# Transformer block chain with mixer, memory, feed-forward and dilated attention stages

A Trainium2 kernel in Tile, and a series of changes to it. Each change is traced through the code, then its result is given.

The kernel runs five stages over 512 rows of width 1024, and nearly every fp32 product is built from a high and a low F32R part (`mm3`, `qk`, `pv`). Weights arrive by DMA in units of at most 1056 columns in `wraw` and are split by ScalarE and VectorE into `whi` and `wlo`. In `mixer` and `dilated` a `Feeder` interleaves generators for scores, transposes and outputs with the projections that make later heads. Matmuls accumulate in one-bank PSUM tiles shared by tag, and ScalarE and VectorE read them out to SBUF. The scheduler orders instructions by the tracked reads and writes of each tile and gives a tile its slot at its first write.

## The inputs

The reference program's inputs, by name, type and shape:

~~~text
x: float32 [1, 512, 1024]
mem: float32 [1, 256, 1024]
g_mix_pre: float32 [1, 1024]
w_in: float32 [1, 1024, 3080]
b_fgate: float32 [1, 8]
rel_bias: float32 [1, 8, 192]
g_fox_out: float32 [1, 512]
g_chunk_out: float32 [1, 512]
w_out: float32 [1, 1024, 1024]
g_mix_post: float32 [1, 1024]
g_mem_pre: float32 [1, 1024]
g_mem_kv: float32 [1, 1024]
w_mem_q: float32 [1, 1024, 1024]
w_mem_kv: float32 [1, 1024, 2048]
w_mem_o: float32 [1, 1024, 1024]
g_mem_post: float32 [1, 1024]
g_ffn_pre: float32 [1, 1024]
w_gate_up: float32 [1, 1024, 5632]
w_down: float32 [1, 2816, 1024]
g_ffn_post: float32 [1, 1024]
mixer_norm_2: float32 [1, 1024]
ffn_norm_2: float32 [1, 1024]
attn_w_in_2: float32 [1, 1024, 4608]
attn_q_gain_2: float32 [1, 3, 64]
attn_k_gain_2: float32 [1, 3, 64]
attn_w_out_2: float32 [1, 512, 1024]
conv_w_in_2: float32 [0, 1024, 2048]
conv_b_in_2: float32 [0, 2048]
conv_dw_w_2: float32 [0, 31, 1024]
conv_dw_b_2: float32 [0, 1024]
conv_ln_g_2: float32 [0, 1024]
conv_ln_b_2: float32 [0, 1024]
conv_w_out_2: float32 [0, 1024, 1024]
conv_b_out_2: float32 [0, 1024]
hgrn_w_in_2: float32 [0, 1024, 4096]
hgrn_lb_logits_2: float32 [1, 1024]
hgrn_norm_g_2: float32 [0, 1024]
hgrn_w_out_2: float32 [0, 1024, 1024]
ffn_w_up_2: float32 [1, 1024, 5632]
ffn_conv_w_2: float32 [1, 3, 5632]
ffn_conv_b_2: float32 [1, 5632]
ffn_w_down_2: float32 [1, 2816, 1024]
~~~

## The kernel

This version passes the check below. Parts that the changes do not touch are left out, as marked.

~~~python
from contextlib import ExitStack
import concourse.bass as bass
import concourse.tile as tile
from concourse import mybir
F32 = mybir.dt.float32
F32R = mybir.dt.float32r
AF = mybir.ActivationFunctionType
ALU = mybir.AluOpType
AX = mybir.AxisListType.X
PSUM = bass.MemoryType.PSUM
DRAM = bass.MemoryType.DRAM
S, D, FF, M = 512, 1024, 2816, 256
NT = S // 128
KD = D // 128
NFF = FF // 128
EPS = 1e-6
NEG = -1e30
BIG = 3.0e38
TABLES = "natural_log_exp_and_others"
C_ID, C_CAUS, C_TRI, C_BAND, C_RES, C_END = 0, 128, 256, 768, 1024, 1152
UNIT = 1056
RATE, RATE1 = 1.0, 1.0
SKEW = 1
RATE2, DELAY = 0.4, 12
ORDER = (1, 4, 4)
class Pair:
    def __init__(self, hi, lo):
        self.hi, self.lo = hi, lo
    def __getitem__(self, key):
        return Pair(self.hi[key], self.lo[key])
class Feeder:
    def __init__(self):
        self.work, self.due = [], 0.0
    def add(self, *generators):
        self.work.extend(generators)
    def step(self, rate=1.0):
        self.due += rate
        while self.due >= 1.0:
            self.due -= 1.0
            if not self.one():
                self.due = 0.0
    def one(self):
        while self.work:
            try:
                next(self.work[0])
                return True
            except StopIteration:
                self.work.pop(0)
        return False
    def drain(self, keep=0):
        while len(self.work) > keep:
            self.one()
class Ahead:
    def __init__(self, makers, ahead):
        self.makers, self.ahead, self.ready = list(makers), ahead, []
    def get(self):
        while self.makers and len(self.ready) <= self.ahead:
            self.ready.append(self.makers.pop(0)())
        return self.ready.pop(0)
class Kernel:
    def __init__(self, tc, args, out):
        self.tc, self.nc, self.a, self.out = tc, tc.nc, args, out
    def mm3(self, ps, lhs, rhs, first, last):
        mm = self.nc.tensor.matmul
        mm(ps, lhs.hi, rhs.hi, start=first, stop=False)
        mm(ps, lhs.hi, rhs.lo, start=False, stop=False)
        mm(ps, lhs.lo, rhs.hi, start=False, stop=last)
    def split(self, pair, src):
        self.nc.scalar.activation(pair.hi, src, AF.Copy)
        self.nc.vector.tensor_sub(pair.lo, src, pair.hi.bitcast(F32))
    def split_scaled(self, pair, src, scale):
        self.nc.scalar.activation(pair.hi, src, AF.Copy, scale=scale)
        self.nc.vector.scalar_tensor_tensor(
            pair.lo, src, scale, pair.hi.bitcast(F32), op0=ALU.mult, op1=ALU.subtract
        )
    def weights(self, parts, kt, n, pools=None):
        nc = self.nc
        raw = self.wraw.tile([128, UNIT], F32, tag="wr", name="wr")
        ph, pl = pools or (self.whi, self.wlo)
        hi = ph.tile([128, UNIT], F32R, tag="wh", name="wh")
        lo = pl.tile([128, UNIT], F32R, tag="wl", name="wl")
        view = lambda t: t[:, : kt * n].rearrange("p (k n) -> p k n", k=kt)
        for c, w, src in parts:
            nc.sync.dma_start(view(raw)[:, :, c : c + w], src)
        self.split(Pair(hi[:, : kt * n], lo[:, : kt * n]), raw[:, : kt * n])
        return Pair(view(hi), view(lo))
    def wcols(self, name, c0, n=128, k0=0, kt=KD, pools=None):
        src = self.a[name].rearrange("(k p) n -> p k n", p=128)[:, k0 : k0 + kt, c0 : c0 + n]
        return self.weights([(0, n, src)], kt, n, pools)
    def rstd(self, ss, n, k=1, more=None):
        nc = self.nc
        r = self.tiny.tile([128, 4 * k], F32, tag=f"r{k}", name="r")
        v, y0, t, y = (r[:, i * k : (i + 1) * k] for i in range(4))
        if more is None:
            nc.vector.tensor_scalar(v, ss, 1.0 / n, EPS, op0=ALU.mult, op1=ALU.add)
        else:
            nc.vector.tensor_scalar(v, ss, more, EPS, op0=ALU.add, op1=ALU.add)
        nc.scalar.activation(t, v, AF.Ln)
        nc.scalar.activation(y0, t, AF.Exp, scale=-0.5)
        nc.vector.tensor_mul(t, y0, y0)
        nc.vector.tensor_mul(t, t, v)
        nc.vector.tensor_scalar(t, t, -0.5, 1.5, op0=ALU.mult, op1=ALU.add)
        nc.vector.tensor_mul(y, y0, t)
        return y
    def square(self, x, ss, n=0):
        self.nc.scalar.activation(self.junk[n], x, AF.Square, scale=D**-0.5, accum_out=ss)
    def parts(self, name):
        return self.tiny.tile([128, NT, 2], F32, tag=name, name=name, bufs=2)
    def gain(self, name):
        g = self.gpool.tile([128, D], F32, tag="g", name="g")
        self.nc.gpsimd.dma_start(g, self.a[name].to_broadcast([128, D]))
        return g
    def turn(self, x, g, y, hT, t):
        nc = self.nc
        for q in range(2):
            xs = self.xpool.tile([128, 512], F32, tag="xs", name="xs")
            c = slice(512 * q, 512 * q + 512)
            nc.vector.scalar_tensor_tensor(xs, x[:, c], y, g[:, c], op0=ALU.mult, op1=ALU.mult)
            ps = self.bank("t", (128, 4, 128))
            for k in range(4):
                nc.tensor.transpose(ps[:, k, :], xs[:, k * 128 : k * 128 + 128], self.ident)
            self.split(hT[:, 4 * q : 4 * q + 4, t * 128 : (t + 1) * 128], ps)
    def pre(self, x, g, hT, t):
        ss = self.tiny.tile([128, 2], F32, tag="ss", name="ss")
        for c in range(2):
            self.square(x[:, c * 512 : (c + 1) * 512], ss[:, c : c + 1])
        self.turn(x, g, self.rstd(ss[:, 0:1], 1, more=ss[:, 1:2]), hT, t)
    def next_stage(self, hT, gn, res, ss):
        nc, sx = self.nc, ss if res is None else self.parts("sx")
        def add(t):
            y = self.rstd(ss[:, t, 0:1], 1, more=ss[:, t, 1:2])
            for c in range(2):
                h = slice(512 * c, 512 * c + 512)
                nc.vector.scalar_tensor_tensor(
                    self.x[:, t, h], self.gained(t)[:, h], y, res(t)[:, h], op0=ALU.mult, op1=ALU.add
                )
                self.square(self.x[:, t, h], sx[:, t, c : c + 1], 1)
        def turn(t):
            y = self.rstd(sx[:, t, 0:1], 1, more=sx[:, t, 1:2])
            self.turn(self.x[:, t, :], gn, y, hT, t)
# ... lines 141 to 145 left out
    def bank(self, tag="mm", shape=(128, 512)):
        return self.psum[tag].tile(list(shape), F32, tag=tag, name=tag)
    def lin_t(self, w, hT, ps, n0=0, n1=S):
        for k in range(KD):
            self.mm3(ps[:, n0:n1], w[:, k, :], hT[:, k, n0:n1], k == 0, k == KD - 1)
    def out_proj(self, lhs, kt, name, row0, evac, last=8, pools=None, at=None, between=None, halves=(0, 1)):
        for c in halves:
            acc = [self.bank() for _ in range(NT)]
# ... lines 154 to 165 left out
            for t in range(NT):
                for k0, w in ws:
                    block(t, k0, w)
                evac(c, t, acc[t])
    def stack_q(self, q1, q2, ps, i, scale):
        nc = self.nc
        own, oth = (slice(0, 64), slice(64, 128))[:: 1 if i == 0 else -1]
        scale = scale if isinstance(scale, float) else scale[own]
        nc.scalar.activation(q1[own], ps[own], AF.Copy, scale=scale)
        nc.scalar.activation(q2[oth], ps[own], AF.Copy, scale=scale)
        nc.vector.scalar_tensor_tensor(
            q2[own], ps[own], scale, q1[own].bitcast(F32), op0=ALU.mult, op1=ALU.subtract
        )
        nc.gpsimd.tensor_scalar(
            q1[oth], q2[own].bitcast(F32), 1.0, 1.0, op0=ALU.mult, op1=ALU.mult
        )
    def stack_k(self, kk, ps, i, scale):
        nc = self.nc
        own, oth = (slice(0, 64), slice(64, 128))[:: 1 if i == 0 else -1]
        scale = scale if isinstance(scale, float) else scale[own]
        nc.scalar.activation(kk[own], ps[own], AF.Copy, scale=scale)
        nc.vector.scalar_tensor_tensor(
            kk[oth], ps[own], scale, kk[own].bitcast(F32), op0=ALU.mult, op1=ALU.subtract
        )
    def qk(self, dst, q1, q2, kk, c0, c1):
        self.nc.tensor.matmul(dst, q1, kk[:, c0:c1], start=True, stop=False)
        self.nc.tensor.matmul(dst, q2, kk[:, c0:c1], start=False, stop=True)
    def pv(self, dst, v, pt, first, last):
        self.nc.tensor.matmul(dst, v, pt.hi, start=first, stop=False)
        self.nc.tensor.matmul(dst, v, pt.lo, start=False, stop=last)
    def merge(self, pool, acc, o, i, r=1):
        nc = self.nc
        rows = slice(64 * i, 64 * i + 64)
        t = pool.tile([128, S], F32, tag="tmp", name="tmp")
# ... lines 200 to 205 left out
    def normed(self, kt=KD):
        return Pair(
            self.hpool.tile([128, kt, S], F32R, tag="hh", name="hh"),
            self.hpool.tile([128, kt, S], F32R, tag="hl", name="hl"),
        )
    def run(self, stop=99):
        with ExitStack() as ctx:
            tc, nc = self.tc, self.nc
            pool = lambda name, bufs, **kw: ctx.enter_context(
                tc.tile_pool(name=name, bufs=bufs, **kw)
            )
            self.const = pool("const", 1)
            self.tiny = pool("tiny", 8)
            self.wraw, self.whi, self.wlo = pool("wraw", 3), pool("whi", 4), pool("wlo", 4)
            self.hpool = pool("hpool", 1)
            self.dram = pool("dram", 1, space=DRAM)
            self.pstack = ExitStack()
            ctx.callback(lambda: self.pstack.close())
            self.c = self.const.tile([128, C_END], F32, name="c")
            nc.scalar.dma_start(self.c, self.a["consts"])
            self.junk = [
                self.const.tile([128, 512], mybir.dt.bfloat16, name=f"junk{n}") for n in range(2)
            ]
            self.ident = self.c[:, C_ID : C_ID + 128]
            self.ones = self.const.tile([128, 2], F32, name="ones")
            nc.vector.memset(self.ones, 1.0)
            nc.scalar.preload_act_table_set(TABLES)
            for n, stage in enumerate((self.mixer, self.memory, self.ffn1, self.dilated, self.ffn2)):
                if n < stop:
                    with ExitStack() as self.stage:
                        stage(ctx)
            if stop < 5 and stop != 1:
                for t in range(NT):
                    nc.sync.dma_start(self.out[t * 128 : (t + 1) * 128, :], self.x[:, t, :])
    def right(self, name, bufs, stack=None):
        return (stack or self.stage).enter_context(
            self.tc.tile_pool(name=name, bufs=bufs, side="right", reuse_waits="tile")
        )
    def use_banks(self, **banks):
        self.pstack.close()
        self.psum = {
            tag: self.pstack.enter_context(
                self.tc.tile_pool(name=f"ps_{tag}", bufs=n, space=PSUM, reuse_waits="tile")
            )
            for tag, n in banks.items()
        }
    def norms(self, stack, xs=2):
        self.gpool = stack.enter_context(self.tc.tile_pool(name="g", bufs=2, reuse_waits="tile"))
        self.xpool = stack.enter_context(self.tc.tile_pool(name="xs", bufs=xs, reuse_waits="tile"))
    def mixer(self, ctx):
        tc, nc, a, const = self.tc, self.nc, self.a, self.const
        hT = self.normed()
        self.use_banks(mm=3, o=1, s=2, t=2)
        gcol = const.tile([128, 8], F32, name="gcol")
        bf = const.tile([128, 8], F32, name="bf")
        lf = const.tile([128, NT, 8], F32, name="lf")
        rel_d = self.dram.tile([8, 128, 640], F32, name="rel_d")
        negc_d = self.dram.tile([8, S], F32, name="negc_d")
        keep = ExitStack()
        one = self.right("one", 1, keep)
        with ExitStack() as st:
            self.norms(st)
            g = self.gain("g_mix_pre")
            xs = []
            for t in range(NT):
                x = self.xpool.tile([128, D], F32, tag="x", name="x", bufs=4)
# ... lines 272 to 275 left out
            nc.gpsimd.dma_start(gcol, a["g_out"])
            nc.gpsimd.dma_start(bf, a["b_fgate"].to_broadcast([128, 8]))
            ext = self.gpool.tile([8, 640], F32, name="ext")
            nc.gpsimd.dma_start(ext[:, 383:575], a["rel_rev"])
            nc.vector.tensor_copy(ext[:, 0:383], ext[:, 383:384].to_broadcast([8, 383]))
            nc.vector.tensor_copy(ext[:, 575:640], ext[:, 574:575].to_broadcast([8, 65]))
            nc.gpsimd.dma_start(rel_d, ext.unsqueeze(1).to_broadcast([8, 128, 640]))
        oT = Pair(one.tile([128, 8, S], F32R, name="oTh"), one.tile([128, 8, S], F32R, name="oTl"))
        rs = []
        with ExitStack() as st:
            vpool, qk, bp, pp, tp, op, sqp = (
                self.right(n, b, st)
                for n, b in (("v", 2), ("qk", 3), ("b", 2), ("p", 4), ("pt", 1), ("o", 2), ("sq", 1))
            )
            w_in = a["w_in"].rearrange("(k p) n -> p k n", p=128)
            feed = Feeder()
            cols = ((0, 512, 1024), (1544, 2056, 2568))
            order = [("v", 0, 0), ("h", 0, 0), ("h", 0, 1), ("v", 0, 1), ("h", 0, 2), ("h", 0, 3),
# ... lines 294 to 312 left out
            def values(kind, half):
# ... lines 314 to 316 left out
                v = vs[kind, half] = vpool.tile([128, NT, 4, 128], F32R, tag="v", name="v")
                for t in range(NT):
                    ps = self.bank()
                    for k in range(KD):
# ... lines 321 to 324 left out
                        if k % 2:
                            yield
                    pv = ps[:, 0:256].rearrange("p (h d) -> p h d", h=4)
                    self.split(Pair(v[:, t, :, 0:64], v[:, t, :, 64:128]), pv)
                    if gate:
                        self.log_gate(lf[:, t, :], ps[:, 256:264], bf)
                if gate:
                    self.cumulate(lf, negc_d, op)
            stacks = {}
            def heads(kind, p):
                new = [
                    [qk.tile([128, S], F32R, tag=n, name=n) for n in ("q1", "q2", "kk")]
                    for _ in range(2)
                ]
                for side in range(2):
                    w, ps = ws.get(), self.bank()
                    for k in range(KD):
                        self.mm3(ps, w[:, k, :], hT[:, k, :], k == 0, k == KD - 1)
                        yield
                    for i in range(2):
                        if side == 0:
                            self.stack_q(*new[i][:2], ps, i, 0.125)
                        else:
                            self.stack_k(new[i][2], ps, i, 1.0)
                stacks[kind, p] = new
            def bias(kind, h):
                b = bp.tile([128, S], F32, tag="b", name="b")
                if kind == 0:
                    nc.gpsimd.dma_start(b, negc_d[h : h + 1, :].to_broadcast([128, S]))
                    bd = bp.tile([128, NT, 128], F32, tag="bd", name="bd")
                    mask = self.c[:, C_CAUS : C_CAUS + 128]
                    nc.gpsimd.tensor_add(
                        bd, b.rearrange("p (i n) -> p i n", i=NT),
                        mask.unsqueeze(1).to_broadcast([128, NT, 128]),
                    )
                    return b, bd
# ... lines 361 to 367 left out
                nc.gpsimd.memset(b[0:64, 448:512], NEG)
                return b, None
            def scores(kind, p, j, out):
                q1, q2, kk = stacks[kind, p][j]
                b, bd = biases.pop((kind, 2 * p + j))
                m = self.tiny.tile([128, 4 * NT], F32, tag="m", name="m")
                for i in range(NT):
                    n, n0 = (i + 1) * 128, i * 128
                    s = self.bank("s")
                    self.qk(s[:, :n], q1[:, n0:n], q2[:, n0:n], kk, 0, n)
                    x = pp.tile([128, n], F32, tag=f"p{i}", name="p")
                    m1, m2, l, r = (m[:, 4 * i + c : 4 * i + c + 1] for c in range(4))
                    ttr = lambda c0, c1, y, start, end: nc.vector.tensor_tensor_reduce(
                        x[:, c0:c1], s[:, c0:c1], y, -1.0, start, ALU.add, ALU.min, end
                    )
                    if kind == 0:
                        if i:
                            ttr(0, n0, b[:, :n0], BIG, m1)
                        ttr(n0, n, bd[:, i, :], m1 if i else BIG, m2)
                    else:
                        ttr(0, n, b[:, S - n :], BIG, m2)
                    nc.scalar.activation(x, x, AF.Exp, bias=m2, scale=-1.0, accum_out=l)
                    nc.vector.reciprocal(r, l)
                    nc.gpsimd.tensor_scalar(x, x, r, 1.0, op0=ALU.mult, op1=ALU.mult)
                    out.append(x)
                    yield
            def turned(ps, half, tags):
                pt = Pair(*(
                    tp.tile([128, 2 + 2 * half, 256], F32R, tag=f"{n}{half}", name="pt")
                    for n in "hl"
                ))
                for i in (2 * half, 2 * half + 1):
                    tr = self.bank(tags[i % len(tags)], (128, 4, 128))
                    for j in range(i + 1):
                        nc.tensor.transpose(tr[:, j, :], ps[i][:, j * 128 : (j + 1) * 128], self.ident)
                    c = (i % 2) * 128
                    self.split(pt[:, : i + 1, c : c + 128], tr[:, : i + 1, :])
                    yield
                return pt
            def weighed(kind, p, j, acc, pt, half):
                v = vs[kind, p // 2][:, :, (2 * p + j) % 4, :]
                last = 2 * half + 1
                for i in range(last + 1):
                    c0 = 128 if i == last else 0
                    self.pv(
                        acc[:, half * 256 + c0 : half * 256 + 256], v[:, i, :],
                        pt[:, i, c0:256], i == 0, i == last,
                    )
            def outputs(kind, p, j, ps, o):
                acc = self.bank("o")
                for half in range(2):
                    pt = yield from turned(ps, half, "t")
                    weighed(kind, p, j, acc, pt, half)
                    if half == 0:
                        yield
                self.merge(op, acc, o, j)
                yield
            def finish(kind, p, o):
                if p == 0:
                    self.sq = sqp.tile([128, S], F32, tag="sq", name="sq")
                    nc.scalar.activation(self.sq, o, AF.Square)
                else:
                    s2 = op.tile([128, S], F32, tag="tmp", name="tmp")
                    nc.scalar.activation(s2, o, AF.Square)
                    nc.gpsimd.tensor_add(self.sq, self.sq, s2)
                n = 4 * kind + p
                self.split_scaled(oT[:, n, :], o, gcol[:, n : n + 1])
                if p == 3:
                    ps = self.bank("t")
# ... lines 437 to 441 left out
                    r = const.tile([128, NT], F32, name=f"rs{kind}")
                    nc.vector.tensor_copy(r, ps[:, :NT])
                    nc.vector.tensor_copy(r, self.rstd(r, 512, NT))
                    rs.append(r)
            biases = {}
            def ask(kind, h):
                if kind < 2 and (kind, h) not in biases:
                    biases[kind, h] = bias(kind, h)
            def attention(kind, p):
# ... lines 451 to 453 left out
                o = op.tile([128, S], F32, tag="o", name="o")
                yield from scores(kind, p, 0, pr[0])
                a, b = scores(kind, p, 1, pr[1]), outputs(kind, p, 0, pr[0], o)
                for _ in range(NT):
                    yield next(a)
                    yield next(b)
                yield from a
                yield from b
                yield from outputs(kind, p, 1, pr[1], o)
                finish(kind, p, o)
            kept = {}
            def scores_only(kind, p):
                kept[p] = [[], []]
                for j in range(2):
                    ask(kind, 2 * p + j)
                    yield from scores(kind, p, j, kept[p][j])
            def outputs_only(kind, ps):
                late = []
                for p in ps:
                    o = op.tile([128, S], F32, tag="o", name="o")
                    for j in range(2):
                        acc = self.bank("o" if j else "mm")
                        for half in range(2):
                            pt = yield from turned(kept[p][j], half, "ts")
                            late.append((p, j, acc, pt, half, o))
                            if len(late) > 1:
                                close(kind, *late.pop(0))
                close(kind, *late.pop(0))
            def close(kind, p, j, acc, pt, half, o):
                weighed(kind, p, j, acc, pt, half)
                if half:
                    self.merge(op, acc, o, j)
                    if j:
                        finish(kind, p, o)
            for what, kind, n in order:
                for _ in (heads if what == "h" else values)(kind, n):
                    feed.step(RATE)
                if what == "h":
                    feed.add((scores_only if kind and n > 1 else attention)(kind, n))
            feed.add(outputs_only(1, (2, 3)))
            first = self.hpool.tile([128, NT, D], F32, tag="hh", name="first")
            while len(rs) < 1:
                feed.one()
            for c in range(2):
                w = [self.wcols("w_out", c * 512, 512, k0, 2) for k0 in (0, 2)]
                for t in range(NT):
                    ps = self.bank()
                    for k in range(4):
                        self.mm3(
                            ps, oT[:, k, t * 128 : (t + 1) * 128], w[k // 2][:, k % 2, :], k == 0, k == 3
                        )
                        feed.step(RATE1)
                    nc.scalar.activation(
                        first[:, t, c * 512 : (c + 1) * 512], ps, AF.Copy, scale=rs[0][:, t : t + 1]
                    )
            feed.drain()
        self.use_banks(mm=4, s=2, t=2)
        self.x = ctx.enter_context(tc.tile_pool(name="x", bufs=1, reuse_waits="tile")).tile([128, NT, D], F32, name="x")
        self.ypool = ctx.enter_context(tc.tile_pool(name="y", bufs=1, reuse_waits="tile"))
        self.link = ExitStack()
        self.norms(self.link)
        xin = self.link.enter_context(tc.tile_pool(name="xin", bufs=1, reuse_waits="tile"))
        self.x0 = xs = {}
        for t in reversed(range(NT)):
            xs[t] = xin.tile([128, D], F32, tag=f"x{t}", name="x")
            nc.gpsimd.dma_start(xs[t], a["x"][t * 128 : (t + 1) * 128, :])
        mem = self.hpool.tile([128, 2, D], F32, tag="hl", name="mem")
        nc.gpsimd.dma_start(mem, a["mem"].rearrange("(t p) d -> p t d", p=128))
        gm, gp = self.gain("g_mem_kv"), self.gain("g_mix_post")
        mT = self.ypool.tile([128, 2, KD, M], F32R, tag="y", name="mT")
        self.mT = mT = Pair(mT[:, 0], mT[:, 1])
        self.sy = self.parts("sy")
        for t in range(2):
            self.pre(mem[:, t, :], gm, mT, t)
        for c in range(2):
            h = slice(c * 512, (c + 1) * 512)
            w = [self.wcols("w_out", c * 512, 512, k0, 2) for k0 in (4, 6)]
            for t in range(NT):
# ... lines 532 to 537 left out
                nc.vector.scalar_tensor_tensor(
                    y, ps, rs[1][:, t : t + 1], first[:, t, h], op0=ALU.mult, op1=ALU.add
                )
                self.square(y, self.sy[:, t, c : c + 1])
                nc.vector.tensor_mul(y, y, gp[:, h])
        keep.close()
    def log_gate(self, lf, z, b):
        nc = self.nc
        t = self.tiny.tile([128, 16], F32, tag="lg", name="lg")
        u, e = t[:, 0:8], t[:, 8:16]
        nc.vector.tensor_add(u, z, b)
        nc.vector.scalar_tensor_tensor(e, u, -1.0, u, op0=ALU.mult, op1=ALU.min)
        nc.scalar.activation(e, e, AF.Exp)
        nc.scalar.activation(e, e, AF.Ln, bias=self.ones[:, 0:1])
        nc.vector.scalar_tensor_tensor(lf, u, 0.0, e, op0=ALU.min, op1=ALU.subtract)
    def cumulate(self, lf, dst, pool):
# ... lines 554 to 560 left out
        c = pool.tile([8, S], F32, tag="tmp", name="negc")
        nc.scalar.activation(c, ps[:8, :], AF.Copy, scale=-1.0)
        nc.gpsimd.dma_start(dst, c)
    def memory(self, ctx):
        nc, mT = self.nc, self.mT
        qp = self.right("q", 1)
        tile_of = lambda c: Pair(
            qp.tile([128, S], F32R, tag=f"h{c}", name="qh"), qp.tile([128, S], F32R, tag=f"l{c}", name="ql")
        )
        qm = []
        with ExitStack() as st:
            both = lambda pool, shape: Pair(
                pool.tile(shape, F32R, name="h"), pool.tile(shape, F32R, name="l")
            )
            km = both(self.right("km", 1, st), [128, KD, M])
            for c in range(KD):
                w = self.wcols("w_mem_kv", c * 128)
                ps = self.bank()
                self.lin_t(w, mT, ps, 0, M)
                self.split(km[:, c, :], ps[:, :M])
            self.hT = hT = self.normed()
            gq = self.gain("g_mem_pre")
            self.gained = lambda t: self.x[:, t, :]
            self.next_stage(hT, gq, lambda t: self.x0[t], self.sy)
            self.link.close()
            vp, pp, tp = (self.right(n, b, st) for n, b in (("vm", 1), ("mp", 3), ("mt", 2)))
            vm = both(vp, [128, 2, D])
            for c in range(2):
                acc = [self.bank() for _ in range(2)]
# ... lines 590 to 595 left out
                                k == 0, k == KD - 1,
                            )
                for t in range(2):
                    self.split(vm[:, t, c * 512 : (c + 1) * 512], acc[t])
            oT = []
            def queries(h):
                for c in (2 * h, 2 * h + 1):
                    w = self.wcols("w_mem_q", c * 128)
                    ps = self.bank()
                    self.lin_t(w, hT, ps)
                    qm.append(tile_of(c))
                    self.split_scaled(qm[c], ps, 1.0 / 16)
            def scores(h):
                res = []
                for half in range(2):
                    s = self.bank("s", (128, 2, M))
                    for i in range(2):
                        n0 = half * 256 + i * 128
                        for c in (2 * h, 2 * h + 1):
                            self.mm3(
                                s[:, i, :], qm[c][:, n0 : n0 + 128], km[:, c, :],
                                c == 2 * h, c == 2 * h + 1,
                            )
                    m = self.tiny.tile([128, 8], F32, tag="mm", name="mm")
                    nc.vector.reduce_max(m[:, 0:2], s, axis=AX)
                    nc.vector.tensor_scalar(m[:, 2:4], m[:, 0:2], -1.0, None, op0=ALU.mult)
                    p = pp.tile([128, 2, M], F32, tag="p", name="p")
                    for i in range(2):
                        nc.scalar.activation(
                            p[:, i, :], s[:, i, :], AF.Exp, bias=m[:, 2 + i : 3 + i],
                            accum_out=m[:, 4 + i : 5 + i],
                        )
                    nc.vector.reciprocal(m[:, 6:8], m[:, 4:6])
                    for i in range(2):
                        nc.gpsimd.tensor_scalar(
                            p[:, i, :], p[:, i, :], m[:, 6 + i : 7 + i], 1.0,
                            op0=ALU.mult, op1=ALU.mult,
                        )
                    res.append(p)
                return res
            def outputs(h, ps):
                acc = [self.bank("s" if h == 3 else "mm") for _ in range(2)]
                for half in range(2):
                    tr = self.bank("t", (128, 2, 2, 128))
                    for i in range(2):
                        for j in range(2):
                            nc.tensor.transpose(
                                tr[:, j, i, :], ps[half][:, i, j * 128 : (j + 1) * 128], self.ident
                            )
                    pt = Pair(
                        tp.tile([128, 2, 256], F32R, tag="h", name="mth"),
                        tp.tile([128, 2, 256], F32R, tag="l", name="mtl"),
                    )
                    self.split(
                        Pair(pt.hi.rearrange("p j n -> p (j n)"), pt.lo.rearrange("p j n -> p (j n)")),
                        tr.rearrange("p j i n -> p (j i n)"),
                    )
                    for n, c in enumerate((2 * h, 2 * h + 1)):
                        for j in range(2):
                            self.mm3(
                                acc[n][:, half * 256 : half * 256 + 256],
                                vm[:, j, c * 128 : (c + 1) * 128], pt[:, j, :], j == 0, j == 1,
                            )
                for n, c in enumerate((2 * h, 2 * h + 1)):
                    oT.append(tile_of(c))
                    self.split(oT[c], acc[n])
# ... lines 662 to 668 left out
            self.gpool = self.stage.enter_context(
                self.tc.tile_pool(name="g1", bufs=1, reuse_waits="tile")
            )
            gp = self.gain("g_mem_post")
            y = self.ypool.tile([128, NT, D], F32, tag="y", name="y")
# ... lines 674 to 690 left out
    def ffn(self, up, down, hidden, evac, pool, bufs, head=4):
# ... lines 692 to 695 left out
        for part in range(3):
# ... lines 697 to 700 left out
            def act(f):
                a = hidden(f, ps.pop((f, 0)), ps.pop((f, 1)))
                acts[f] = Pair(
                    ahp.tile([128, S], F32R, tag="a", name="ah"),
                    alp.tile([128, S], F32R, tag="a", name="al"),
# ... lines 706 to 726 left out
    def ffn1(self, ctx):
        nc = self.nc
        pool = self.right("f", 2)
        def hidden(f, g, u):
            s = pool.tile([128, S], F32, tag="s", name="s")
# ... lines 732 to 734 left out
        y = self.ypool.tile([128, NT, D], F32, tag="y", name="y")
        ss = self.parts("sy")
        self.norms(self.stage)
        gp, gn = self.gain("g_ffn_post"), self.gain("mixer_norm_2")
        def evac(part, c, t, ps):
            h = slice(c * 512, (c + 1) * 512)
            dst = y[:, t, h]
# ... lines 742 to 754 left out
    def dilated(self, ctx):
        nc, hT, const = self.nc, self.hT, self.const
        gq = const.tile([128, 6], F32, name="gq")
# ... lines 758 to 761 left out
        o01 = self.ypool.tile([128, 2, 4, S], F32, tag="y", name="o01")
        w_in = self.a["attn_w_in_2"].rearrange("(k p) n -> p k n", p=128)
        with ExitStack() as st:
# ... lines 765 to 768 left out
            hotf = op.tile([8, 4, 128], F32, tag="tmp", name="hotf")
            nc.gpsimd.dma_start(hotf, self.a["onehot"])
            hot = op.tile([8, 4, 128], F32R, tag="hot", name="hot", bufs=1)
            nc.vector.tensor_copy(hot, hotf)
            o2 = lp.tile([128, 4, S], F32, name="o2", bufs=1)
            stats = [self.tiny.tile([128, 2, 8, NT], F32, name=f"st{g}", bufs=1) for g in range(3)]
            feed = Feeder()
            order = [("v", 0, 2), ("h", 0, 0), ("h", 0, 1), ("h", 0, 2), ("h", 0, 3),
                     ("v", 1, 0), ("h", 1, 0), ("h", 1, 1), ("v", 1, 1), ("h", 1, 2), ("h", 1, 3),
# ... lines 778 to 791 left out
            def tokens(k, b, r):
                if r == 1:
                    return hT[:, k, b * 128 : (b + 1) * 128]
                f = lambda x: x[:, k, :].rearrange("p (m r) -> p r m", r=r)[:, b, :]
                return Pair(f(hT.hi), f(hT.lo))
            def values(g, n):
                halves = (0, 1) if n == 2 else (n,)
                w = {h: [ws.get(), ws.get()] for h in halves}
                for h in halves:
                    vs[g, h] = vpool.tile([128, NT, 4, 128], F32R, tag="v", name="v")
                for b in range(NT):
                    for h in halves:
                        ps = self.bank()
                        for k in range(KD):
# ... lines 806 to 808 left out
                            )
                            yield
                        pv = ps[:, 0:256].rearrange("p (h d) -> p h d", h=4)
                        v = vs[g, h]
                        self.split(Pair(v[:, b, :, 0:64], v[:, b, :, 64:128]), pv)
            stacks = {}
            def heads(g, p):
                w = [ws.get(), ws.get()]
                turned = [self.bank("x"), self.bank("x")]
                new = stacks[g, p] = [
                    [qk.tile([128, S], F32R, tag=n, name=n) for n in ("q1", "q2", "kk")]
                    for _ in range(2)
                ]
                def turn(half, n):
                    for b in range(2):
                        for i, dst in enumerate(turned):
                            c = (2 * half + b) * 128
                            nc.tensor.transpose(
                                dst[:, c : c + 128],
                                n[:, b * 256 + i * 128 : b * 256 + i * 128 + 128], self.ident,
                            )
                    if half:
                        for i in range(2):
                            self.stack_q(*new[i][:2], turned[0], i, gq[:, g : g + 1])
                            self.stack_k(new[i][2], turned[1], i, gq[:, 3 + g : 4 + g])
                        feed.add((scores_only if (g, p) in LAST else attention)(g, p))
                for half in range(2):
                    ps = self.bank("mm", (128, 2, 256))
                    for b in range(2):
                        for k in range(KD):
                            self.mm3(
                                ps[:, b, :], tokens(k, 2 * half + b, ORDER[g]),
                                w[k // 4][:, k % 4, :], k == 0, k == KD - 1,
                            )
                            yield
                    n = npool.tile([128, 8, 64], F32, tag="n", name="n")
                    pv = ps.rearrange("p b (h d) -> p (b h) d", d=64)
                    nc.scalar.activation(n, pv, AF.Square)
                    ss = self.tiny.tile([128, 8], F32, tag="ss8", name="ss8")
                    nc.vector.reduce_sum(ss, n, axis=AX)
                    r = self.rstd(ss, 64, 8)
                    nc.vector.tensor_mul(n, pv, r.unsqueeze(2).to_broadcast([128, 8, 64]))
                    nf = n.rearrange("p h d -> p (h d)")
                    later.append([DELAY, lambda half=half, nf=nf: turn(half, nf)])
            LAST = ((2, 2), (2, 3))
            blk = lambda x, b: x[:, b * 128 : (b + 1) * 128]
            def scores(g, p, j, ps):
                q1, q2, kk = stacks[g, p][j]
                h = 2 * p + j
                at = lambda n, b: stats[g][:, n, h, b : b + 1]
                for half in range(2):
                    if g == 0 or half == 0:
                        s = self.bank("s", (128, 2, 256) if g == 0 else (128, 4, 128))
                        x = pp.tile([128, 2, 256] if g == 0 else [128, 4, 128], F32, tag="p", name="p")
                    for b in (2 * half, 2 * half + 1):
                        if g == 0:
                            c0 = 128 if b == 0 else 0
                            sb, xb = s[:, b % 2, c0:], x[:, b % 2, c0:]
                            mask = self.c[:, C_BAND + c0 : C_BAND + 256]
                            k0 = (b - 1) * 128 + c0
                        else:
                            m0 = C_CAUS if g == 1 else C_RES
                            sb, xb, mask, k0 = s[:, b, :], x[:, b, :], self.c[:, m0 : m0 + 128], b * 128
                        self.qk(sb, blk(q1, b), blk(q2, b), kk, k0, (b + 1) * 128)
                        nc.vector.tensor_tensor_reduce(
                            xb, sb, mask, -1.0, BIG, ALU.add, ALU.min, at(0, b)
                        )
                        nc.scalar.activation(
                            xb, xb, AF.Exp, bias=at(0, b), scale=-1.0, accum_out=at(1, b)
                        )
                        ps.append(xb)
                    if half:
                        r = self.tiny.tile([128, NT], F32, tag="rl", name="rl")
                        nc.vector.reciprocal(r, stats[g][:, 1, h, :])
                        for b in range(NT):
                            nc.gpsimd.tensor_scalar(
                                ps[b], ps[b], r[:, b : b + 1], 1.0, op0=ALU.mult, op1=ALU.mult
                            )
                    yield
            def parts(g):
                if g == 0:
                    return ((0, 0), (0, 1), (1, 1)), ((2, 2), (2, 3), (1, 2), (3, 3))
                return (tuple((b, b) for b in range(NT)),)
            def turned_p(g, ps, part):
                tr = self.bank("t", (128, 4, 128))
                n = len(part)
                for i, (j, b) in enumerate(part):
                    c = (j - b + 1) * 128 - (128 if b == 0 else 0) if g == 0 else 0
                    nc.tensor.transpose(tr[:, i, :], ps[b][:, c : c + 128], self.ident)
                pt = Pair(
                    tp.tile([128, 4, 128], F32R, tag="h", name="pth"),
                    tp.tile([128, 4, 128], F32R, tag="l", name="ptl"),
                )
                self.split(pt[:, :n, :], tr[:, :n, :])
                return pt
            def weighed(g, p, j, acc, pt, part):
                h = (2 * p + j) % 4
                i = 0
                while i < len(part):
                    k, b = part[i]
                    n = 2 if g == 0 and i == 0 else 1
                    f = lambda x: x[:, i : i + n, :].rearrange("p j n -> p (j n)")
                    first = i == 0 or g > 0
                    self.pv(
                        acc[:, b * 128 : (b + n) * 128], vs[g, p // 2][:, k, h, :],
                        Pair(f(pt.hi), f(pt.lo)), first, g > 0 or i + n == len(part),
                    )
                    i += n
            def out_of(g, p):
                return o01[:, g, p, :] if g < 2 else o2[:, p, :]
            def outputs(g, p, j, ps):
                acc = self.bank("o")
                for part in parts(g):
                    pt = turned_p(g, ps, part)
                    yield
                    weighed(g, p, j, acc, pt, part)
                    yield
                self.merge(op, acc, out_of(g, p), j, ORDER[g])
            def attention(g, p):
                pr = [[], []]
                yield from scores(g, p, 0, pr[0])
                a, b = scores(g, p, 1, pr[1]), outputs(g, p, 0, pr[0])
                for _ in range(2):
                    yield next(a)
                    yield next(b)
                yield from a
                yield from b
                yield from outputs(g, p, 1, pr[1])
            kept = {}
            def scores_only(g, p):
                kept[p] = [[], []]
                for j in range(2):
                    yield from scores(g, p, j, kept[p][j])
            def log_sums(g):
                x = self.tiny.tile([128, 8, NT], F32, name=f"lse{g}", bufs=1)
# ... lines 944 to 946 left out
            def reorder(x):
# ... lines 948 to 950 left out
                y = lp.tile([8, S], F32, tag="wh", name="lT")
# ... lines 952 to 958 left out
                z = self.tiny.tile([128, 8, NT], F32, name="lse0r", bufs=1)
# ... lines 960 to 963 left out
            def spread(x):
# ... lines 965 to 967 left out
                w = Pair(
                    lp.tile([8, S], F32R, tag="wh", name="wh"), lp.tile([8, S], F32R, tag="wl", name="wl")
                )
                view = lambda y: y.rearrange("p (m r) -> p r m", r=4)
                self.split(Pair(view(w.hi), view(w.lo)), tr[:8])
                return w
            def combine(g, w, p):
# ... lines 975 to 981 left out
                if g == 2:
                    oT[p] = Pair(*(pp.tile([128, S], F32R, tag="p", name="oT") for _ in range(2)))
# ... lines 984 to 1004 left out
            m = self.tiny.tile([128, 8, NT], F32, name="lmax", bufs=1)
# ... lines 1006 to 1016 left out
            late = []
            def close(p, j, acc, pt):
                weighed(2, p, j, acc, pt, parts(2)[0])
                self.merge(op, acc, out_of(2, p), j, ORDER[2])
# ... lines 1021 to 1050 left out
    def ffn2(self, ctx):
        nc = self.nc
        pool = self.right("f", 2)
        cw = self.const.tile([128, 2 * NFF, 4], F32, name="cw")
        nc.gpsimd.dma_start(cw, self.a["conv"])
        def conv(n, ps, tag):
            u = pool.tile([128, S], F32, tag=tag, name=tag)
# ... lines 1058 to 1064 left out
        def hidden(f, g, u):
# ... lines 1066 to 1068 left out
            return g
        def evac(part, c, t, ps):
            x = self.x[:, t, c * 512 : (c + 1) * 512]
            nc.vector.tensor_add(x, ps, x)
# ... lines 1073 to 1121 left out
def kernel(**inputs):
# ... lines 1123 to 1126 left out
    for n, v in _arrays(inputs).items():
        arrays[f"in_{n}_dram"] = v
        args[n] = nc.dram_tensor(
            f"in_{n}_dram", v.shape, mybir.dt.from_np(v.dtype), kind="ExternalInput"
        ).ap()
    out = nc.dram_tensor("out_0_dram", (S, D), F32, kind="ExternalOutput").ap()
# ... lines 1133 to 1137 left out
~~~

## The check

Each version is built for the chip and then run in the instruction-level simulator with its race detector on. The run must end, and the outputs must be finite and agree with the reference within bounds. A version can fail by a data race (a PSUM bank conflict among them), a semaphore race, a deadlock, NaN or inf, wrong values, a read of memory that it has not written, or a refusal by the build. The simulator fills memory that was never written with NaN and refuses most reads of bytes that still belong to an earlier tile. Tile gives a tile its slot at its first write; tiles of one tag take their slots in the order in which the code first writes them, while other ready work may be reordered; a deadlock over slots is found when the kernel is built.

## Change 1, to the kernel above

~~~diff
--- before.py
+++ after.py
@@ -21,6 +21,7 @@
 UNIT = 1056
 RATE, RATE1 = 1.0, 1.0
 SKEW = 1
+SOON = 100
 RATE2, DELAY = 0.4, 12
 ORDER = (1, 4, 4)
 class Pair:
@@ -60,6 +61,8 @@
 class Kernel:
     def __init__(self, tc, args, out):
         self.tc, self.nc, self.a, self.out = tc, tc.nc, args, out
+    def soon(self):
+        return self.tc.high_priority(offset=SOON)
     def mm3(self, ps, lhs, rhs, first, last):
         mm = self.nc.tensor.matmul
         mm(ps, lhs.hi, rhs.hi, start=first, stop=False)
@@ -255,7 +258,7 @@
     def mixer(self, ctx):
         tc, nc, a, const = self.tc, self.nc, self.a, self.const
         hT = self.normed()
-        self.use_banks(mm=3, o=1, s=2, t=2)
+        self.use_banks(mm=2, o=2, s=2, t=2)
         gcol = const.tile([128, 8], F32, name="gcol")
         bf = const.tile([128, 8], F32, name="bf")
         lf = const.tile([128, NT, 8], F32, name="lf")
@@ -325,7 +328,8 @@
                         if k % 2:
                             yield
                     pv = ps[:, 0:256].rearrange("p (h d) -> p h d", h=4)
-                    self.split(Pair(v[:, t, :, 0:64], v[:, t, :, 64:128]), pv)
+                    with self.soon():
+                        self.split(Pair(v[:, t, :, 0:64], v[:, t, :, 64:128]), pv)
                     if gate:
                         self.log_gate(lf[:, t, :], ps[:, 256:264], bf)
                 if gate:
@@ -342,10 +346,11 @@
                         self.mm3(ps, w[:, k, :], hT[:, k, :], k == 0, k == KD - 1)
                         yield
                     for i in range(2):
-                        if side == 0:
-                            self.stack_q(*new[i][:2], ps, i, 0.125)
-                        else:
-                            self.stack_k(new[i][2], ps, i, 1.0)
+                        with self.soon():
+                            if side == 0:
+                                self.stack_q(*new[i][:2], ps, i, 0.125)
+                            else:
+                                self.stack_k(new[i][2], ps, i, 1.0)
                 stacks[kind, p] = new
             def bias(kind, h):
                 b = bp.tile([128, S], F32, tag="b", name="b")
@@ -472,7 +477,7 @@
                 for p in ps:
                     o = op.tile([128, S], F32, tag="o", name="o")
                     for j in range(2):
-                        acc = self.bank("o" if j else "mm")
+                        acc = self.bank("o")
                         for half in range(2):
                             pt = yield from turned(kept[p][j], half, "ts")
                             late.append((p, j, acc, pt, half, o))
@@ -492,8 +497,7 @@
                     feed.add((scores_only if kind and n > 1 else attention)(kind, n))
             feed.add(outputs_only(1, (2, 3)))
             first = self.hpool.tile([128, NT, D], F32, tag="hh", name="first")
-            while len(rs) < 1:
-                feed.one()
+            feed.drain()
             for c in range(2):
                 w = [self.wcols("w_out", c * 512, 512, k0, 2) for k0 in (0, 2)]
                 for t in range(NT):
@@ -502,11 +506,9 @@
                         self.mm3(
                             ps, oT[:, k, t * 128 : (t + 1) * 128], w[k // 2][:, k % 2, :], k == 0, k == 3
                         )
-                        feed.step(RATE1)
                     nc.scalar.activation(
                         first[:, t, c * 512 : (c + 1) * 512], ps, AF.Copy, scale=rs[0][:, t : t + 1]
                     )
-            feed.drain()
         self.use_banks(mm=4, s=2, t=2)
         self.x = ctx.enter_context(tc.tile_pool(name="x", bufs=1, reuse_waits="tile")).tile([128, NT, D], F32, name="x")
         self.ypool = ctx.enter_context(tc.tile_pool(name="y", bufs=1, reuse_waits="tile"))
@@ -810,7 +812,8 @@
                             yield
                         pv = ps[:, 0:256].rearrange("p (h d) -> p h d", h=4)
                         v = vs[g, h]
-                        self.split(Pair(v[:, b, :, 0:64], v[:, b, :, 64:128]), pv)
+                        with self.soon():
+                            self.split(Pair(v[:, b, :, 0:64], v[:, b, :, 64:128]), pv)
             stacks = {}
             def heads(g, p):
                 w = [ws.get(), ws.get()]
@@ -843,11 +846,12 @@
                             yield
                     n = npool.tile([128, 8, 64], F32, tag="n", name="n")
                     pv = ps.rearrange("p b (h d) -> p (b h) d", d=64)
-                    nc.scalar.activation(n, pv, AF.Square)
-                    ss = self.tiny.tile([128, 8], F32, tag="ss8", name="ss8")
-                    nc.vector.reduce_sum(ss, n, axis=AX)
-                    r = self.rstd(ss, 64, 8)
-                    nc.vector.tensor_mul(n, pv, r.unsqueeze(2).to_broadcast([128, 8, 64]))
+                    with self.soon():
+                        nc.scalar.activation(n, pv, AF.Square)
+                        ss = self.tiny.tile([128, 8], F32, tag="ss8", name="ss8")
+                        nc.vector.reduce_sum(ss, n, axis=AX)
+                        r = self.rstd(ss, 64, 8)
+                        nc.vector.tensor_mul(n, pv, r.unsqueeze(2).to_broadcast([128, 8, 64]))
                     nf = n.rearrange("p h d -> p (h d)")
                     later.append([DELAY, lambda half=half, nf=nf: turn(half, nf)])
             LAST = ((2, 2), (2, 3))
~~~

The change adds `soon()` around several PSUM evacuations in `mixer` and `dilated`, moves one bank from `mm` to `o`, puts every `outputs_only` accumulator in `o`, and drains `feed` before `first` is computed. Two things are to be checked: whether the raised writes still find slots that earlier work can release, and whether two `mm` and two `o` banks cover every accumulator live at once in `mixer`.

In `mixer` the raised `split` first writes `v` (two slots), and the raised `stack_q` and `stack_k` first write `q1`, `q2` and `kk` (three slots each). `with self.soon():` adds no tile and moves no line, so each tag keeps its code order; a raised write whose slot is held is not ready and lets other work pass. The second `q1` of `heads(0, 1)` is the fourth of its tag and takes the slot of the first one, whose last readers are the four trips of `scores`. Eight calls of `feed.step(RATE)` come before it, and those readers use `s` banks, so they wait for no later raised write.

The banks sum to 2 + 2 + 2 + 2 = 8. In `values`, `heads` and the projection into `first`, each `mm` tile is filled and read out before the next is written, and no printed fed generator takes `mm` any more. In `outputs_only`, `late` delays `weighed` by one half: the second half of one `acc` is weighed and merged, and only then is the next `acc` first written. One `o` is live at a time, and two banks cover it.

Verdict: it passes the check.

Result: the version passed the check.

## Change 2, to the kernel above

~~~diff
--- before.py
+++ after.py
@@ -216,7 +216,7 @@
             )
             self.const = pool("const", 1)
             self.tiny = pool("tiny", 8)
-            self.wraw, self.whi, self.wlo = pool("wraw", 3), pool("whi", 4), pool("wlo", 4)
+            self.wraw, self.whi, self.wlo = pool("wraw", 3), pool("whi", 3), pool("wlo", 3)
             self.hpool = pool("hpool", 1)
             self.dram = pool("dram", 1, space=DRAM)
             self.pstack = ExitStack()
@@ -472,7 +472,7 @@
                 for p in ps:
                     o = op.tile([128, S], F32, tag="o", name="o")
                     for j in range(2):
-                        acc = self.bank("o" if j else "mm")
+                        acc = self.bank("o")
                         for half in range(2):
                             pt = yield from turned(kept[p][j], half, "ts")
                             late.append((p, j, acc, pt, half, o))
@@ -492,8 +492,7 @@
                     feed.add((scores_only if kind and n > 1 else attention)(kind, n))
             feed.add(outputs_only(1, (2, 3)))
             first = self.hpool.tile([128, NT, D], F32, tag="hh", name="first")
-            while len(rs) < 1:
-                feed.one()
+            feed.drain()
             for c in range(2):
                 w = [self.wcols("w_out", c * 512, 512, k0, 2) for k0 in (0, 2)]
                 for t in range(NT):
@@ -502,11 +501,9 @@
                         self.mm3(
                             ps, oT[:, k, t * 128 : (t + 1) * 128], w[k // 2][:, k % 2, :], k == 0, k == 3
                         )
-                        feed.step(RATE1)
                     nc.scalar.activation(
                         first[:, t, c * 512 : (c + 1) * 512], ps, AF.Copy, scale=rs[0][:, t : t + 1]
                     )
-            feed.drain()
         self.use_banks(mm=4, s=2, t=2)
         self.x = ctx.enter_context(tc.tile_pool(name="x", bufs=1, reuse_waits="tile")).tile([128, NT, D], F32, name="x")
         self.ypool = ctx.enter_context(tc.tile_pool(name="y", bufs=1, reuse_waits="tile"))
~~~

The change cuts `whi` and `wlo` from four slots to three, takes every `outputs_only` accumulator from `o`, and drains `feed` before the first half of the output projection. Two things are to be checked: whether every set of weights that `values`, `heads` and `out_proj` hold at once fits three slots, and whether each `acc` in the single `o` bank is merged before the next is first written.

`weights` gives each unit one `wh` and one `wl` tile, of which three now fit. In `dilated`, `order` begins with `("v", 0, 2)`, so `w = {h: [ws.get(), ws.get()] for h in halves}` makes four units: 8 k of 256 columns are 2048 per half, and `UNIT` is 1056. `for b in range(NT)` uses all four in every trip. Block (b 0, h 1) starts on unit three, then needs unit four and stalls holding an `mm` bank; every later h 1 block that gets a bank does the same.

PSUM has eight banks (the Trainium skill, "PSUM — Partial Sum Buffer"). Tags `mm`, `x`, `s`, `t` and `o` share them and `heads` holds two `x`, so `mm` has three or fewer. With three, (0, 1), (1, 1) and (2, 1) hold them and (3, 0) waits; with fewer, an earlier h 0 block waits. Unit four waits for a slot, units one and two for (3, 0), (3, 0) for a bank, the banks for unit four: a circle.

In `outputs_only`, `late` lags one half, so each `acc` is merged before the next is first written; one `o` bank serves.

Verdict: it deadlocks.

Result: the version deadlocked.

~~~text
DeadlockException: Deadlock detected!
Tile wh_7507 (needed by I-7510, InstActivation from kernel.py::69) is waiting for a slot of tag 'wh' (without tag= or offset=, a tile's tag is its name) of pool 'whi' (bufs=3); all of that tag's slots are held by wh_7489, wh_7495, wh_7501.
Tile wr_7744 (needed by I-7747, InstDMACopy from kernel.py::84) is waiting for a slot of tag 'wr' (without tag= or offset=, a tile's tag is its name) of pool 'wraw' (bufs=3); all of that tag's slots are held by wr_7506, wr_7512, wr_7519.
Tile mm_7636 (needed by I-7637, InstMatmult from kernel.py::65) is waiting for a slot of tag 'mm' (without tag= or offset=, a tile's tag is its name) of pool 'ps_mm' (bufs=2); all of that tag's slots are held by mm_7555, mm_7609.
[cut]
~~~

## Change 3, to the kernel above

~~~diff
--- before.py
+++ after.py
@@ -255,7 +255,7 @@
     def mixer(self, ctx):
         tc, nc, a, const = self.tc, self.nc, self.a, self.const
         hT = self.normed()
-        self.use_banks(mm=3, o=1, s=2, t=2)
+        self.use_banks(mm=2, o=2, s=2, t=2)
         gcol = const.tile([128, 8], F32, name="gcol")
         bf = const.tile([128, 8], F32, name="bf")
         lf = const.tile([128, NT, 8], F32, name="lf")
@@ -472,7 +472,7 @@
                 for p in ps:
                     o = op.tile([128, S], F32, tag="o", name="o")
                     for j in range(2):
-                        acc = self.bank("o" if j else "mm")
+                        acc = self.bank("o")
                         for half in range(2):
                             pt = yield from turned(kept[p][j], half, "ts")
                             late.append((p, j, acc, pt, half, o))
@@ -492,8 +492,7 @@
                     feed.add((scores_only if kind and n > 1 else attention)(kind, n))
             feed.add(outputs_only(1, (2, 3)))
             first = self.hpool.tile([128, NT, D], F32, tag="hh", name="first")
-            while len(rs) < 1:
-                feed.one()
+            feed.drain()
             for c in range(2):
                 w = [self.wcols("w_out", c * 512, 512, k0, 2) for k0 in (0, 2)]
                 for t in range(NT):
@@ -502,11 +501,9 @@
                         self.mm3(
                             ps, oT[:, k, t * 128 : (t + 1) * 128], w[k // 2][:, k % 2, :], k == 0, k == 3
                         )
-                        feed.step(RATE1)
                     nc.scalar.activation(
                         first[:, t, c * 512 : (c + 1) * 512], ps, AF.Copy, scale=rs[0][:, t : t + 1]
                     )
-            feed.drain()
         self.use_banks(mm=4, s=2, t=2)
         self.x = ctx.enter_context(tc.tile_pool(name="x", bufs=1, reuse_waits="tile")).tile([128, NT, D], F32, name="x")
         self.ypool = ctx.enter_context(tc.tile_pool(name="y", bufs=1, reuse_waits="tile"))
~~~

The change moves one bank from `mm` to `o` in `mixer`, takes every `outputs_only` accumulator from `o`, and drains `feed` before the first half of the output projection instead of during it. Two things are to be checked: whether two `mm` banks suffice for all tiles of that tag live at once, and whether `oT` and `rs[0]` are complete when the projection into `first` reads them.

`use_banks(mm=2, o=2, s=2, t=2)` takes eight banks, as many as 3 + 1 + 2 + 2. In `values` each t fills one `mm` bank, and `split` and `log_gate` read it before the next `self.bank()`. In `heads` each side fills one, and `stack_q` or `stack_k` reads it out. The loop into `first` fills one per t, and an activation reads it. Between their yields the fed generators run, and after the diff those take `s`, `t` and `o`: `acc = self.bank("o" if j else "mm")` was the last printed use of `mm` among them. One `mm` tile is live at a time in code order, and the second bank is overlap.

`feed.drain()` loops until `work` is empty, so every generator ends before the projection is issued. `order` lists `("h", 0, 0)` to `("h", 0, 3)` on its first line, and `Feeder` runs its list in order. Each `attention(0, p)` ends in `finish`, which writes `oT[:, p, :]`; p 3 appends the first entry of `rs`. The projection reads `oT[:, k, ...]` for k 0 to 3 and `rs[0]`, all written earlier in the code, so its reads wait for those writes.

Verdict: it passes the check.

Result: the version passed the check.

## Change 4, on top of change 1

~~~diff
--- before.py
+++ after.py
@@ -579,7 +579,8 @@
                 w = self.wcols("w_mem_kv", c * 128)
                 ps = self.bank()
                 self.lin_t(w, mT, ps, 0, M)
-                self.split(km[:, c, :], ps[:, :M])
+                with self.soon():
+                    self.split(km[:, c, :], ps[:, :M])
             self.hT = hT = self.normed()
             gq = self.gain("g_mem_pre")
             self.gained = lambda t: self.x[:, t, :]
@@ -598,7 +599,8 @@
                                 k == 0, k == KD - 1,
                             )
                 for t in range(2):
-                    self.split(vm[:, t, c * 512 : (c + 1) * 512], acc[t])
+                    with self.soon():
+                        self.split(vm[:, t, c * 512 : (c + 1) * 512], acc[t])
             oT = []
             def queries(h):
                 for c in (2 * h, 2 * h + 1):
@@ -606,7 +608,8 @@
                     ps = self.bank()
                     self.lin_t(w, hT, ps)
                     qm.append(tile_of(c))
-                    self.split_scaled(qm[c], ps, 1.0 / 16)
+                    with self.soon():
+                        self.split_scaled(qm[c], ps, 1.0 / 16)
             def scores(h):
                 res = []
                 for half in range(2):
~~~

The change wraps the splits that write `km`, `vm` and `qm` in `memory` in `soon()`, raising their scheduling priority. Two things are to be checked: whether the first writes of `km` and `vm` wait for the release of earlier tiles in the same bytes, and whether the `qm` and `oT` tiles sharing tags from `tile_of` can take their slots in code order without a circular wait.

`km` comes from `self.right("km", 1, st)` and `vm` from `("vm", 1)`; `right` opens pools with `side="right", reuse_waits="tile"`. Pools of `mixer` such as `v`, `qk` and `one` were on that side, and they closed with `st` and `keep`. The last accesses of their tiles are `mixer` instructions, earlier in the code, and none of them reads `km` or `vm`. The splits write after those tiles are released, since `soon()` chooses among ready instructions and removes no dependency. A split that waits holds an `mm` bank, but a tag's first writes follow the code, so the earlier work has its banks first.

`tile_of(c)` uses tags `h{c}` and `l{c}` in a pool with one slot each. Each tag carries two tiles: `qm[c]` from `queries`, then `oT[c]` from `outputs`. After its own split, `qm[c]` is read only by `scores(h)` with c in `(2 * h, 2 * h + 1)`. `outputs(h, ps)` takes the tiles that `scores(h)` returned, so the chain runs `qm[c]`, scores, transposes, `acc`, `oT[c]`. The `oT[c]` write waits for those readers, and no step of that chain needs `oT[c]`; a raised `qm` write for another head has other tags. No wait turns back.

Verdict: it passes the check.

Result: the version passed the check.

## Change 5, on top of change 3

~~~diff
--- before.py
+++ after.py
@@ -21,6 +21,7 @@
 UNIT = 1056
 RATE, RATE1 = 1.0, 1.0
 SKEW = 1
+SOON = 100
 RATE2, DELAY = 0.4, 12
 ORDER = (1, 4, 4)
 class Pair:
@@ -216,7 +217,7 @@
             )
             self.const = pool("const", 1)
             self.tiny = pool("tiny", 8)
-            self.wraw, self.whi, self.wlo = pool("wraw", 3), pool("whi", 4), pool("wlo", 4)
+            self.wraw, self.whi, self.wlo = pool("wraw", 3), pool("whi", 3), pool("wlo", 3)
             self.hpool = pool("hpool", 1)
             self.dram = pool("dram", 1, space=DRAM)
             self.pstack = ExitStack()
@@ -255,7 +256,7 @@
     def mixer(self, ctx):
         tc, nc, a, const = self.tc, self.nc, self.a, self.const
         hT = self.normed()
-        self.use_banks(mm=2, o=2, s=2, t=2)
+        self.use_banks(mm=3, o=1, s=2, t=2)
         gcol = const.tile([128, 8], F32, name="gcol")
         bf = const.tile([128, 8], F32, name="bf")
         lf = const.tile([128, NT, 8], F32, name="lf")
~~~

The change adds the constant `SOON`, cuts `whi` and `wlo` from four slots to three, and sets the `mixer` banks to three `mm` and one `o`. Two things are to be checked: whether `outputs_only` finishes with each `acc` in the one `o` bank before the next is first written, and whether the weights held together by `values`, `heads` and `out_proj` fit three slots.

`outputs_only` appends each half to `late` and closes the one before it. The second half of one `acc` is weighed and merged when the next tile's first half is appended, and that next `acc` gets its first `weighed` only one half later. The single `o` bank is therefore free at each first write. `SOON` is read by nothing.

`whi` and `wlo` have three slots. In `dilated`, `order` starts with `("v", 0, 2)`, so `w = {h: [ws.get(), ws.get()] for h in halves}` makes four units, and each trip of `for b in range(NT)` uses all four. Block (b 0, h 1) runs its first four k from unit three, then needs unit four and stalls holding an `mm` bank. The h 1 blocks of later b that get a bank stall the same way. Of eight PSUM banks, `x` holds two in `heads` and `s`, `t`, `o` take at least one each, which leaves `mm` three or fewer. With three, (0, 1), (1, 1) and (2, 1) hold all of them, and (3, 0) waits; with fewer, an earlier h 0 block waits. Unit four waits for a slot, units one and two keep theirs for (3, 0), (3, 0) waits for a bank, and the banks wait for unit four: the circle is closed.

Verdict: it deadlocks.

Result: the version deadlocked.

~~~text
DeadlockException: Deadlock detected!
Tile wh_7507 (needed by I-7510, InstActivation from kernel.py::70) is waiting for a slot of tag 'wh' (without tag= or offset=, a tile's tag is its name) of pool 'whi' (bufs=3); all of that tag's slots are held by wh_7489, wh_7495, wh_7501.
Tile wr_7744 (needed by I-7747, InstDMACopy from kernel.py::85) is waiting for a slot of tag 'wr' (without tag= or offset=, a tile's tag is its name) of pool 'wraw' (bufs=3); all of that tag's slots are held by wr_7506, wr_7512, wr_7519.
Tile mm_7636 (needed by I-7637, InstMatmult from kernel.py::66) is waiting for a slot of tag 'mm' (without tag= or offset=, a tile's tag is its name) of pool 'ps_mm' (bufs=2); all of that tag's slots are held by mm_7555, mm_7609.
[cut]
~~~
